# A change to a kernel

A Trainium2 kernel in raw Bass. Each change is traced through the code before it is run; then its result is given, and at the end why.

## The inputs

From the reference program:

~~~python
D_MODEL = 1024
BATCH = 1
SEQ = 512
DEPTH = 1
DEC_BATCH = 1
DEC_SEQ = 256
PAST_LEN = 128
A_HEADS = 4
A_HD = 64
A_VD = 2 * A_HD
A_ROT = A_HD // 4
A_THETA = 500000.0
Q_BLOCK = 128
R_HEADS = 4
R_DK = 64
R_DV = 2 * R_DK
R_CHUNK = 128
R_THETA = 10000.0
N_GROUPS = 4
EXPERTS_PER_GROUP = 8
N_EXPERTS = N_GROUPS * EXPERTS_PER_GROUP
TOP_K = 2
D_EXPERT = 512
EXPERT_BLOCK = 256
EPS = 1e-6
A_QK_W = A_HEADS * 2 * A_HD
A_V_W = A_HEADS * A_VD
R_QK_W = R_HEADS * R_DK
R_V_W = R_HEADS * R_DV
IN_WIDTHS = (A_QK_W, A_QK_W, A_V_W, R_QK_W, R_QK_W, R_V_W, R_V_W, D_MODEL, D_MODEL)
D_IN = sum(IN_WIDTHS)
kernel_name = 'hybrid_diffattn_retention_hmoe'
_drawn_inputs = setup_inputs
def setup_inputs(seed: int = 0) -> dict:
    key = jax.random.key(seed)
    ks = jax.random.split(key, 24)
    f32 = jnp.float32
    def nrm(k, shape, scale):
        return jax.random.normal(k, shape, f32) * scale
    base_decay = jnp.log(-jnp.log1p(-(2.0 ** (-5.0 - jnp.arange(R_HEADS, dtype=f32)))))
    return {
        'x_prompt': nrm(ks[0], (BATCH, SEQ, D_MODEL), 1.0),
        'x_sample': nrm(ks[1], (DEC_BATCH, DEC_SEQ, D_MODEL), 1.0),
        'attn_norm_g': 1.0 + nrm(ks[2], (DEPTH, D_MODEL), 0.02),
        'w_in': nrm(ks[3], (DEPTH, D_MODEL, D_IN), D_MODEL ** -0.5),
        'lam_q1': nrm(ks[4], (DEPTH, A_HD), 0.1),
        'lam_k1': nrm(ks[5], (DEPTH, A_HD), 0.1),
        'lam_q2': nrm(ks[6], (DEPTH, A_HD), 0.1),
        'lam_k2': nrm(ks[7], (DEPTH, A_HD), 0.1),
        'subln_g': 1.0 + nrm(ks[8], (DEPTH, A_VD), 0.02),
        'ret_decay_f': base_decay[None, :] + nrm(ks[9], (DEPTH, R_HEADS), 0.05),
        'ret_decay_b': base_decay[None, :] + nrm(ks[10], (DEPTH, R_HEADS), 0.05),
        'w_pa': nrm(ks[11], (DEPTH, A_V_W, D_MODEL), A_V_W ** -0.5),
        'w_pb': nrm(ks[12], (DEPTH, R_V_W, D_MODEL), R_V_W ** -0.5),
        'w_out': nrm(ks[13], (DEPTH, D_MODEL, D_MODEL), D_MODEL ** -0.5),
        'ffn_norm_g': 1.0 + nrm(ks[14], (DEPTH, D_MODEL), 0.02),
        'w_rg': nrm(ks[15], (DEPTH, D_MODEL, N_GROUPS), D_MODEL ** -0.5),
        'b_rg': nrm(ks[16], (DEPTH, N_GROUPS), 0.01),
        'w_re': nrm(ks[17], (DEPTH, N_GROUPS, D_MODEL, EXPERTS_PER_GROUP), D_MODEL ** -0.5),
        'b_re': nrm(ks[18], (DEPTH, N_GROUPS, EXPERTS_PER_GROUP), 0.01),
        'w1': nrm(ks[19], (DEPTH, N_EXPERTS, D_MODEL, D_EXPERT), D_MODEL ** -0.5),
        'w3': nrm(ks[20], (DEPTH, N_EXPERTS, D_MODEL, D_EXPERT), D_MODEL ** -0.5),
        'w2': nrm(ks[21], (DEPTH, N_EXPERTS, D_EXPERT, D_MODEL), D_EXPERT ** -0.5),
        'final_norm_g': 1.0 + nrm(ks[22], (D_MODEL,), 0.02),
    }
def setup_inputs(seed=0):
    import zlib
    import numpy as np
    out = dict(_drawn_inputs(seed))
    spreads = {}
    factors = {'subln_g': 2.948,
     'b_rg': 15.713,
     'b_re': 7.74,
     'final_norm_g': 22.544,
     'ffn_norm_g': 2.703}
    for name, (base, spread) in spreads.items():
        noise = np.random.default_rng([zlib.crc32(name.encode()), seed]).standard_normal(out[name].shape)
        drawn = base * np.exp(spread * noise) if base else spread * noise
        out[name] = jnp.asarray(drawn.astype(out[name].dtype))
    for name, factor in factors.items():
        out[name] = (out[name] * factor).astype(out[name].dtype)
    return out
~~~

## The kernel

This version passes the check below. Parts that the changes do not touch are left out, as marked.

~~~python
from contextlib import ExitStack
import concourse.bass as bass
from concourse import mybir
F32 = mybir.dt.float32
F32R = mybir.dt.float32r
I32 = mybir.dt.int32
U32 = mybir.dt.uint32
ALU = mybir.AluOpType
ACT = mybir.ActivationFunctionType
AX = mybir.AxisListType
P = 128
D = 1024
KC = D // P
# ... lines 14 to 32 left out
KB = 1024
RELW = 7 * P
PIECE = 2048
RAWS = 6
HLS = 4
ZP = 2 * NCH
PP = 8
PRE = ZP + PP
# ... lines 41 to 47 left out
    _c[_name] = (_n, _n + _w)
    _n += _w
NCST = _n
def constants():
    import numpy as np
    t = np.zeros((P, NCST), np.float32)
    def put(name, v):
        a, b = _c[name]
        t[:, a:b] = v
    i = np.arange(P)
    put("ident", np.eye(P))
    put("tri", (i[:, None] < i[None, :]).astype(np.float32))
    put("ones", 1.0)
    put("rel", np.arange(RELW)[None, :] - 3 * P - i[:, None])
    for rot, theta, cn, sn in ((16, 500000.0, "cosA", "sinA"), (64, 10000.0, "cosR", "sinR")):
        inv = np.float32(theta) ** (-np.arange(0, rot, 2, dtype=np.float32) / np.float32(rot))
        inv = inv.astype(np.float32)
        ang = (np.arange(512, dtype=np.float32)[:, None] * inv[None, :]).astype(np.float32)
        for f, n in ((np.cos, cn), (np.sin, sn)):
            v = f(ang.astype(np.float64)).astype(np.float32).reshape(4, P, rot // 2)
            put(n, v.transpose(1, 0, 2).reshape(P, -1))
    e = np.arange(NE)
    put("e128", e * CAP)
    put("grank", NG - np.arange(NG))
    put("erank", EPG - e % EPG)
    put("iota", np.arange(P))
    put("thr", CAP * np.arange(1, MAXB))
    put("quart", QR * np.arange(1, 4))
    put("tok", i[:, None] + P * np.arange(NT)[None, :])
    return t
def hybrid_layer(nc, A):
    ctx = ExitStack()
    base = (nc.sbuf_base + 63) // 64 * 64
    RAW_O, HL_O, D_O, E_O = 0, 48 * KB, 112 * KB, 160 * KB
# ... lines 82 to 87 stand in the diff
    xTl = at("xTl", D_O + 24 * KB, [P, KC, T], F32R)
    oTh = [at(f"oTh{b}", D_O + b * 12 * KB, [P, H, T], F32R) for b in range(2)]
    oTl = [at(f"oTl{b}", D_O + (2 + b) * 12 * KB, [P, H, T], F32R) for b in range(2)]
    mTh = [at(f"mTh{s}", D_O + s * 4 * KB, [P, KC, P], F32R) for s in range(2)]
    mTl = [at(f"mTl{s}", D_O + 8 * KB + s * 4 * KB, [P, KC, P], F32R) for s in range(2)]
    x2 = at("x2", D_O + 16 * KB, [P, NT, D])
    CST_O = E_O
    cst = at("cst", CST_O, [P, NCST])
    W_O = CST_O + (NCST * 4 + 63) // 64 * 64
    off = [W_O]
    def small(name, shape, dt=F32):
        n = 4
        for s in shape[1:]:
            n *= s
        t = at(name, off[0], shape, dt)
        off[0] += (n + 31) // 32 * 32
        return t
    gn1 = small("gn1", [P, KC])
    ssq = small("ssq", [P, 32])
    rstd = small("rstd", [P, 32])
    rs_a = small("rs_a", [P, 32])
    gsub = small("gsub", [P, 1])
    lamv = small("lamv", [P, 4])
    decay = small("decay", [P, 8])
    mx = small("mx", [P, 2, 2])
    nm = small("nm", [P, 2, 2])
    sume = small("sume", [P, 2, 2])
    rc = small("rc", [P, 2, 2])
    gates = small("gates", [P, 2, NT])
    slotf = small("slotf", [P, 2, NT])
    sloti = small("sloti", [P, 2, NT], U32)
    idxt = small("idxt", [P, NB + 1], I32)
    gq = small("gq", [P, 4, NT, NG])
    v6 = small("v6", [P, 9, NT])
# ... lines 122 to 127 left out
    F_O = off[0]
# ... lines 129 to 138 left out
    zqk = [at("zqk0", F_O, [P, 4, 1024]), at("zqk1", RAW_O, [P, 2, 1024])]
    zr = [at("zr0", F_O + 16 * KB, [P, 4, 512]), at("zr1", RAW_O + 8 * KB, [P, 2, 512])]
    zv = [at("zv0", HL_O + 24 * KB, [P, 4, 512]), at("zv1", RAW_O + 12 * KB, [P, 2, 512])]
    zvr = [at("zvr0", HL_O + 32 * KB, [P, 4, 512]), at("zvr1", RAW_O + 16 * KB, [P, 2, 512])]
    zgr = [at("zgr0", HL_O + 40 * KB, [P, 4, 512]), at("zgr1", RAW_O + 20 * KB, [P, 2, 512])]
# ... lines 144 to 147 left out
    wdec = at("wdec", RAW_O + 32 * KB, [P, H, RELW])
# ... lines 149 to 152 left out
    oun = [at("oun0", F_O + 20 * KB, [P, 4, 512]), at("oun1", RAW_O, [P, 2, 512])]
    yun = [at("yun0", F_O + 28 * KB, [P, 4, 512]), at("yun1", RAW_O + 4 * KB, [P, 2, 512])]
# ... lines 155 to 171 left out
    run = at("run", D_O + 7 * KB + 128, [P, 2, NE // 2 + NE])
    first = at("first", D_O + 7 * KB + 512, [P, NE])
    last_row = at("last_row", D_O + 7 * KB + 640, [P, NE])
    bt = at("bt", D_O + 8 * KB, [P, (MAXB - 1) * NE])
    sbf = at("sbf", D_O + 9 * KB + 640, [P, 2, 2, NT])
    Bt = at("Bt", D_O + 10 * KB, [P, 2 * NT, NB + 1])
    Rt = at("Rt", D_O + 12 * KB + 512, [P, NT, P])
    XT_O = D_O
    eTh = at("eTh", XT_O, [P, KC, P], F32R)
    eTl = at("eTl", XT_O + 4 * KB, [P, KC, P], F32R)
    hTh = at("hTh", XT_O + 8 * KB, [P, 4, P], F32R)
    hTl = at("hTl", XT_O + 10 * KB, [P, 4, P], F32R)
    sg = at("sg", XT_O + 12 * KB, [P, 512])
    hh = at("hh", XT_O + 14 * KB, [P, 512])
    xg = at("xg", XT_O + 40 * KB, [P, D])
    ystage = at("ystage", XT_O + 44 * KB, [P, D])
    ehi = whi + [at(f"whi{s}", F_O + s % 4 * 8 * KB, [P, PIECE], F32R) for s in (4, 5)]
    elo = wlo + [at(f"wlo{s}", F_O + (2 + s % 4) * 8 * KB, [P, PIECE], F32R) for s in (4, 5)]
    ya = [[at(f"ya{t}{k}", RAW_O + (2 * t + k) * 4 * KB, [P, D]) for k in range(2)] for t in range(NT)]
    gf = at("gf", HL_O, [P, D])
    yo = [at(f"yo{t}", HL_O + (1 + t) * 4 * KB, [P, D]) for t in range(NT)]
    fj = [at(f"fj{s}", HL_O + (7 + s) * 4 * KB, [P, D]) for s in range(2)]
    ps = [ctx.enter_context(nc.psum_tensor(f"ps{i}", [P, 512], F32)) for i in range(8)]
    def C(name):
        a, b = _c[name]
        return cst[:, a:b]
    ident = C("ident")
    z_d = nc.dram_tensor("z_scratch", [T, D_IN], F32, kind="Internal").ap()
    xn_d = nc.dram_tensor("xn_scratch", [T, D], F32, kind="Internal").ap()
    y_d = nc.dram_tensor("y_scratch", [NB * CAP, D], F32, kind="Internal").ap()
    def sem(name):
        return ctx.enter_context(nc.semaphore(name))
    with ctx:
        s_cst = sem("s_cst")
# ... lines 206 to 211 stand in the diff
        s_pe = sem("s_pe")
        s_sq = sem("s_sq")
        s_dv = sem("s_dv")
        s_rstd1 = sem("s_rstd1")
        s_xs = sem("s_xs")
        s_nT = sem("s_nT")
        s_nth = sem("s_nth")
        s_ntc = sem("s_ntc")
        s_ntl = sem("s_ntl")
        s_zmm = sem("s_zmm")
        s_zev = sem("s_zev")
        s_zst = [sem(f"s_zst{s}") for s in range(4)]
        s_zlq = [sem(f"s_zlq{s}") for s in range(2)]
        s_zlv = [sem(f"s_zlv{s}") for s in range(2)]
        s_decay = sem("s_decay")
        s_lame = sem("s_lame")
        s_warg = sem("s_warg")
        s_wexp = sem("s_wexp")
        s_gsub = sem("s_gsub")
        s_rotv = sem("s_rotv")
        s_rotp = sem("s_rotp")
        s_pl = sem("s_pl")
        s_osq = sem("s_osq")
        s_sg = sem("s_sg")
        s_silu = sem("s_silu")
        s_rstd2 = sem("s_rstd2")
        s_ony = sem("s_ony")
        s_qT = sem("s_qT")
        s_qTc = sem("s_qTc")
        s_sc = sem("s_sc")
        s_sc0 = sem("s_sc0")
        s_mx = sem("s_mx")
        s_ex = sem("s_ex")
        s_a = sem("s_a")
# ... lines 246 to 318 left out
        e_w = {"w1": A["w1"][0].rearrange("e (p c) f -> e p (c f)", c=KC),
               "w3": A["w3"][0].rearrange("e (p c) f -> e p (c f)", c=KC),
               "w2": A["w2"][0].rearrange("e (p c) n -> e p (c n)", c=4)}
# ... lines 322 to 324 left out
        def rest_done(eng, e, j):
            if j == 1:
                eng.wait_ge(s_lo1, e + 1)
            else:
                eng.wait_ge(s_lo, 5 * e + (PRE + j + (j == 0)))
        def expert_of(eng, b):
            return eng.value_load(served[0:1, bass.ds(b, 1)], min_val=0, max_val=NE)
# ... lines 332 to 334 left out
        def rotary(eng, link, v, half, cs, sn, tmp):
# ... lines 336 to 343 left out
            eng.tensor_tensor(x1, r[0], r[1], ALU.subtract)
            link(eng.tensor_tensor(x2_, r[2], r[3], ALU.add))
        @block.sync
        def _(sp):
# ... lines 348 to 356 left out
            def z_piece(i, j):
                c = bass.ds(i * 1024 + (j // 2) * 512, 512)
                sp.dma_start(raw[j][:, :].rearrange("p (c n) -> p c n", n=512),
                             w_in[:, 4 * (j % 2):4 * (j % 2) + 4, c]).then_inc(s_raw[j], 16)
# ... lines 361 to 367 left out
            def z_pieces(i):
                for j in range(4):
                    sp.wait_ge(s_lo, 4 * i + (j - 3))
# ... lines 371 to 386 left out
            sp.wait_ge(s_lo, ZP)
# ... lines 388 to 392 left out
            def p_piece(p):
                slot = (3 + p) % RAWS
                dst = raw[slot][:, :].rearrange("p (c n) -> p c n", n=512)
                if p < 4:
                    src = w_pab[p % 2][:, :, (p // 2) * 512:(p // 2) * 512 + 512]
                else:
                    q = p - 4
                    src = w_out[:, 4 * (q % 2):4 * (q % 2) + 4, (q // 2) * 512:(q // 2) * 512 + 512]
                sp.dma_start(dst, src).then_inc(s_raw[slot], 16)
# ... lines 402 to 409 left out
                sp.wait_ge(s_zst[k], 16 * NCH * NT // 4)
            sp.wait_ge(s_rm, 24)
            p_piece(1)
            p_piece(2)
            sp.wait_ge(s_oTl, 8)
            gate_half(0)
            gate_half(1)
            sp.wait_ge(s_ry, 24)
            sp.wait_ge(s_o, 24)
            sp.wait_ge(s_silu, 2)
            p_piece(4)
            p_piece(5)
            gate_half(2)
            sp.wait_ge(s_oT, 16)
            p_piece(3)
            for k in range(3, 2 * NT):
                gate_half(k)
                if k in (4, 6):
                    p = 4 + k // 2
                    sp.wait_ge(s_lo, ZP + p - 5)
                    p_piece(p)
            sp.wait_ge(s_mgd, 2 * NT)
            sp.wait_ge(s_ys, 16 * NZ)
            sp.dma_start(g2[:, :], A["ffn_norm_g"].partition_broadcast(P)[:, 0, :]).then_inc(s_rp, 16)
            sp.dma_start(wrt[:, :, 0:NG], A["w_rg"][0].rearrange("(p c) g -> p c g", c=KC)).then_inc(s_rp, 16)
            for g in range(NG):
                sp.dma_start(wrt[:, :, NG + g * EPG:NG + (g + 1) * EPG],
                             A["w_re"][0, g].rearrange("(p c) e -> p c e", c=KC)).then_inc(s_rp, 16)
            sp.dma_start(brt[:, 0:NG], A["b_rg"].partition_broadcast(P)[:, 0, :]).then_inc(s_rp, 16)
            sp.dma_start(brt[:, NG:NG + NE],
                         A["b_re"].rearrange("a g e -> a (g e)").partition_broadcast(P)[:, 0, :]).then_inc(s_rp, 16)
            for t in range(NT):
                if t == 0:
                    sp.wait_ge(s_mgd, 2 * NT)
                else:
# ... lines 445 to 455 stand in the diff
                e_pieces(e)
            sp.wait_ge(s_md, 1)
            sp.dma_start(gf[:, :], A["final_norm_g"].rearrange("(a n) -> a n", a=1).partition_broadcast(P)[:, 0, :]).then_inc(s_gf, 16)
            for t in (0, 1, 3, 4, 2, 5):
                if t < 3:
                    sp.wait_ge(s_yf, t + 1)
                else:
                    sp.wait_ge(s_yl, t - 2)
                sp.dma_start(o_tiles[t], yo[t][:, :]).then_inc(s_out, 16)
            sp.wait_ge(s_out, 16 * NT)
        @block.tensor
        def _(pe):
            def split_mm(out, ah, al, bh, bl, first, last):
                pe.matmul(out, ah, bh, start=first, stop=False)
                pe.matmul(out, ah, bl, start=False, stop=False)
                return pe.matmul(out, al, bh, start=False, stop=last)
            def input_columns(t):
                pe.wait_ge(s_xs, t + 1)
                for j in range(2):
                    n = 2 * t + j
                    if n >= 4:
                        pe.wait_ge(s_ntc, n - 3)
                    for c in range(4):
                        mm = pe.transpose(ps[4 + n % 4][:, c * P:(c + 1) * P],
                                          xin[:, t, 4 * j + c::KC], ident)
                    mm.then_inc(s_nT, 1)
            pe.wait_ge(s_cst, 16)
            input_columns(0)
            input_columns(1)
            def z_chunk(i, m):
                for t in range(NT):
                    if isinstance(i, int) and m == 0:
                        pe.wait_ge(s_nth, 2 * t + 2)
                        pe.wait_ge(s_ntl, 2 * t + 2)
                    bank = ps[(6 * m + t) % 4]
# ... lines 491 to 493 left out
                    for j in range(2):
                        s = 2 * m + j
                        if t == 0:
                            pe.wait_ge(s_lo, 4 * i + (s + 1))
# ... lines 498 to 512 left out
            def to_columns(s):
                for g in range(12):
# ... lines 515 to 519 left out
                    for t in range(SEQ_NT[s]):
                        src = zqk[s][:, t, g * P:(g + 1) * P] if g < 8 else zr[s][:, t, (g - 8) * P:(g - 7) * P]
                        mm = pe.transpose(ps[4 + 2 * (g % 2)][:, t * P:(t + 1) * P], src, ident)
# ... lines 523 to 541 left out
            def attend(s, i0):
                nt = SEQ_NT[s]
                S = nt * P
# ... lines 545 to 617 left out
            for n in range(4 * NT):
# ... lines 619 to 627 left out
                if t == 0:
                    pe.wait_ge(s_lo, ZP + m + 1)
# ... lines 630 to 662 left out
            for t in range(NT):
# ... lines 664 to 666 left out
                for n in range(2):
                    if t >= 1:
                        pe.wait_ge(s_x2, 2 * t + n - 1)
                    for j in range(2):
                        p = 2 * n + j
                        if t == 0:
                            pe.wait_ge(s_lo, ZP + 4 + p + 1)
# ... lines 674 to 711 left out
            def e_block(b, last):
                e = expert_of(pe, b)
                pe.wait_ge(s_eTl, 2 * b + 2)
                for m in range(2):
                    for j in range(2):
                        q = 2 * m + j
                        rest_done(pe, e, q)
                        for k in range(4):
                            c = 4 * j + k
                            mm = split_mm(ps[m][:, :], eTh[:, c, :], eTl[:, c, :],
                                          ehi[q][:, k * 512:(k + 1) * 512], elo[q][:, k * 512:(k + 1) * 512],
# ... lines 723 to 736 left out
                for j in range(2):
                    q = 4 + j
                    rest_done(pe, e, q)
                    parts = [(k, n, slice(k * D + n * 512, k * D + n * 512 + 512)) for k in range(2) for n in range(2)]
                    for k, n, w in parts:
                        c = 2 * j + k
                        pe.matmul(ps[6 + n][:, :], hTh[:, c, :], ehi[q][:, w], start=(c == 0), stop=False)
                        pe.matmul(ps[6 + n][:, :], hTh[:, c, :], elo[q][:, w], start=False, stop=False)
                    if j == 0:
                        pe.wait_ge(s_hTl, b + 1)
                    for k, n, w in parts:
                        c = 2 * j + k
                        mm = pe.matmul(ps[6 + n][:, :], hTl[:, c, :], ehi[q][:, w], start=False, stop=(c == 3))
# ... lines 750 to 754 left out
            pe.sem_inc(s_h1, 2)
            pe.sem_inc(s_hT, 1)
            pe.sem_inc(s_y, 1)
# ... lines 758 to 761 left out
        def _(act):
            def hi_piece(slot_raw, use, slot, freed=None):
                act.wait_ge(s_raw[slot_raw], 16 * use)
                if freed is not None:
                    act.wait_ge(*freed)
                act.activation(ehi[slot][:, :], raw[slot_raw][:, :], ACT.Copy).then_inc(s_hi, 1)
# ... lines 768 to 777 left out
            def input_hi(t):
                for n in (2 * t, 2 * t + 1):
                    act.wait_ge(s_ntc, n + 1)
                    act.activation(xTh[:, 4 * (n % 2):4 * (n % 2) + 4, t * P:(t + 1) * P],
                                   junk[:, (n % 2) * 512:(n % 2 + 1) * 512].rearrange("p (c k) -> p c k", k=P),
                                   ACT.Copy).then_inc(s_nth, 1)
# ... lines 784 to 787 left out
            hi_piece(0, 1, 0)
# ... lines 789 to 791 left out
            hi_piece(1, 1, 1)
# ... lines 793 to 804 left out
            def z_out(i, m, t):
# ... lines 806 to 810 left out
                act.activation(zst[k][:, :], ps[k][:, :], ACT.Copy).then_inc(s_zev, 1)
            def z_step(i, last=False):
                first = isinstance(i, int) and i == 0
                for m in range(2):
                    for t in range(NT):
                        z_out(i, m, t)
                        if t in (0, 2):
                            j = t // 2
                            if m == 0:
                                hi_piece(2 + j, i + 1, 2 + j,
                                         None if first else (s_zmm, 12 * i) if j else (s_pe, 2 * i))
                            elif not last:
                                hi_piece(j, i + 2, j, (s_zmm, 12 * i + 6) if j else (s_pe, 2 * i + 1))
# ... lines 824 to 830 left out
            def columns_out(s):
                S = SEQ_NT[s] * P
                for g in range(12):
# ... lines 834 to 837 left out
                    act.activation(dst, ps[4 + 2 * (g % 2)][:, 0:S], ACT.Copy).then_inc(s_qTc, 1)
            n_sq = [0]
            def square(src, col):
# ... lines 841 to 844 left out
                act.activation(sqj[:, q % 4, :], src, ACT.Square, accum_out=ssq[:, col:col + 1]).then_inc(s_osq, 1)
            def attend(s, i0):
                nt = SEQ_NT[s]
                S = nt * P
                i1 = i0 + H * nt
                def exps(n):
# ... lines 851 to 853 left out
                    for c in range(2):
                        src = ps[2 * (n % 2) + c][:, 0:S] if s == 0 else ps[n % 2][:, c * S:(c + 1) * S]
                        e = act.activation(prob[n % 2][:, c, 0:S], src, ACT.Exp,
# ... lines 857 to 868 left out
                for n in range(i0, i1):
# ... lines 870 to 882 left out
                    act.activation(attT[n % 2][:, 0:S], ps[4][:, 0:S], ACT.Copy).then_inc(s_aTc, 1)
                    if s == 1 and n > i0:
                        columns_hi(0, n - i0 - 1)
                    if s == 1 and n == i0 + 4:
                        act.wait_ge(s_o, 16)
                        act.wait_ge(s_ry, 16)
                        hi_piece(3, 6, P_HI[0])
# ... lines 890 to 896 left out
                    v = oun[s][:, t, h * VD:(h + 1) * VD]
                    o = act.mul(v, v, rstd[:, 4 * t + h:4 * t + h + 1])
                o.then_inc(s_on, 1)
            def columns_hi(s, q):
                b, h = q // H, q % H
                act.wait_ge(s_oT, 8 * s + q + 1)
                cols = slice(SEQ_T0[s] * P, (SEQ_T0[s] + SEQ_NT[s]) * P)
                act.activation(oTh[b][:, h, cols], ps[O_BANK[s][h]][:, 0:SEQ_NT[s] * P], ACT.Copy,
                               scale=gsub[:, 0:1] if b == 0 else 1.0).then_inc(s_oTh, 1)
            columns_out(0)
            attend(0, 0)
            columns_out(1)
            attend(1, 16)
            columns_hi(0, 7)
            def gate(k):
                act.wait_ge(s_gl[k % 2], 16 * (k // 2 + 1))
                act.activation(gat[k % 2][:, :, :], gat[k % 2][:, :, :], ACT.Sigmoid).then_inc(s_sgm, 1)
            def merge_hi(p):
                hi_piece((3 + p) % RAWS, (6, 1, 1, 6, 6, 6, 7, 2)[p], P_HI[p % 4],
                         (s_gs, (p // 2 - 1) * 2 * NT - (p + 1) % 2) if p >= 4 else None)
            act.wait_ge(s_o, 24)
            act.wait_ge(s_ry, 24)
            merge_hi(1)
            for h in range(H):
                normalise(1, h)
            gate(0)
            gate(1)
            for q in range(2 * H):
                columns_hi(1, q)
            merge_hi(2)
            gate(2)
            gate(3)
            merge_hi(3)
            for k in range(4, 2 * NT):
                gate(k)
# ... lines 932 to 939 stand in the diff
                    act.wait_ge(s_mT, n + 1)
                    if t >= 2:
                        act.wait_ge(s_w, 2 * (t - 1))
                    act.activation(mTh[t % 2][:, 4 * j:4 * j + 4, :].rearrange("p c k -> p (c k)"),
                                   ps[4 + n % 2][:, :], ACT.Copy).then_inc(s_mTh, 1)
            def route_copy(t):
                for j in range(2):
                    act.wait_ge(s_rTm, 2 * t + j + 1)
                    if t >= 1:
                        act.wait_ge(s_lg, t)
                    act.activation(rT[:, 4 * j:4 * j + 4, :].rearrange("p c k -> p (c k)"),
                                   ps[j][:, :], ACT.Copy).then_inc(s_rTc, 1)
            merged_hi(0)
            merge_hi(6)
            merge_hi(7)
            for t in range(NT):
                if t + 1 < NT:
                    merged_hi(t + 1)
                if t >= 1:
                    route_copy(t - 1)
                act.wait_ge(s_x2, 2 * t + 2)
                if t >= 2:
                    act.wait_ge(s_rst[t % 2], 16 * (t // 2))
                    act.wait_ge(s_rTm, 2 * (t - 1))
                act.activation(rrow[t % 2][:, :], x2[:, t, :], ACT.Square, accum_out=ssq[:, t:t + 1]).then_inc(s_sq2, 1)
            route_copy(NT - 1)
            for j in range(6):
                e_hi0(j)
            act.wait_ge(s_re, 1)
            act.activation(gq[:, 1, :, :], gq[:, 0, :, :], ACT.Exp).then_inc(s_re, 1)
            act.activation(v6[:, 3, :], v6[:, 2, :], ACT.Exp).then_inc(s_re, 1)
            act.wait_ge(s_nb, 1)
            nb = act.value_load(nbi[0:1, 0:1], min_val=NE, max_val=NB)
            def x_hi(n, j):
                act.wait_ge(s_eT, n * 2 + (j + 1))
                act.activation(eTh[:, 4 * j:4 * j + 4, :].rearrange("p c k -> p (c k)"), ps[2 + j][:, :],
                               ACT.Copy).then_inc(s_eTh, 1)
# ... lines 977 to 983 stand in the diff
                    e, e1 = expert_of(act, b), expert_of(act, b + 1)
                def next_pieces(js):
                    if not last:
                        with act.If(e1 > e):
                            for j in js:
                                e_hi(b + 1, e1, j)
                next_pieces((0,))
                act.wait_ge(s_h1, 2 * b + 3)
                act.wait_ge(s_h, b + 1)
                act.activation(sg[:, :], ps[0][:, :], ACT.Sigmoid).then_inc(s_sgm, 1)
                next_pieces((1,))
                act.wait_ge(s_hT, b + 2)
                act.wait_ge(s_y, b + 1)
                act.activation(hTh[:, :, :].rearrange("p c k -> p (c k)"), ps[4][:, :], ACT.Copy).then_inc(s_hTh, 1)
                if not last:
                    x_hi(b + 1, 0)
                    x_hi(b + 1, 1)
                next_pieces((2, 3, 4))
                act.wait_ge(s_y, b + 2)
                act.wait_ge(s_ys, 16 * b + 16 * NZ)
                for n in range(2):
                    act.activation(ystage[:, n * 512:(n + 1) * 512], ps[6 + n][:, :], ACT.Copy).then_inc(s_yc, 1)
                next_pieces((5,))
            x_hi(0, 0)
            x_hi(0, 1)
            act.sem_inc(s_yc, 2)
            with act.Fori(0, nb - 1) as b:
                e_block(b, last=False)
            e_block(nb - 1, last=True)
            for t in range(NT):
                act.wait_ge(s_c2, t + 1)
                if t >= 2:
                    act.wait_ge(s_sq3, t - 1)
                act.activation(fj[t % 2][:, :], x2[:, t, :], ACT.Square, accum_out=ssq[:, t:t + 1]).then_inc(s_sq3, 1)
# ... lines 1018 to 1021 left out
        def _(dve):
# ... lines 1023 to 1027 left out
            def lo_piece(slot_raw, slot, q, slot_hi=None):
                dve.wait_ge(s_hi, q)
                hi = ehi[slot if slot_hi is None else slot_hi]
                dve.tensor_tensor(elo[slot][:, :], raw[slot_raw][:, :], hi[:, :].bitcast(F32),
                                  ALU.subtract).then_inc(s_lo, 1)
# ... lines 1033 to 1046 left out
            dve.sem_inc(s_lame, 1)
            dve.wait_ge(s_lame, 2)
            link(dve.tensor_tensor(lamv[:, 0:1], lamv[:, 3:4], lamv[:, 2:3], ALU.subtract))
            link(dve.tensor_scalar(lamv[:, 0:1], lamv[:, 0:1], -LAM_INIT, None, ALU.add))
            link(dve.tensor_scalar(gsub[:, :], gsub[:, :], 1.0 - LAM_INIT, None, ALU.mult))
            dve.sem_inc(s_gsub, 1)
# ... lines 1053 to 1059 left out
            dve.sem_inc(s_rstd1, 1)
# ... lines 1061 to 1070 left out
            def input_columns(t):
                input_gain(2 * t)
                input_gain(2 * t + 1)
                for n in (2 * t, 2 * t + 1):
                    dve.wait_ge(s_nth, n + 1)
                    sl = (slice(None), slice(4 * (n % 2), 4 * (n % 2) + 4), slice(t * P, (t + 1) * P))
                    dve.tensor_tensor(xTl[sl], half_columns(n), xTh[sl].bitcast(F32), ALU.subtract).then_inc(s_ntl, 1)
            lo_piece(0, 0, 1)
            input_columns(0)
            lo_piece(1, 1, 2)
# ... lines 1081 to 1083 left out
            dve.sem_inc(s_rstd1, 1)
            for t in range(2, NT):
                input_columns(t)
            for j in range(2, 4):
                lo_piece(j, j, j + 1)
            def z_lo(i):
                for j in range(4):
                    lo_piece(j, j, 4 * i + (j + 1))
# ... lines 1092 to 1095 left out
            dve.sem_inc(s_warg, 1)
# ... lines 1097 to 1107 left out
            dve.sem_inc(s_rotv, 1)
            def attend(s, i0):
                nt = SEQ_NT[s]
                S = nt * P
# ... lines 1112 to 1169 left out
            def norms(s):
# ... lines 1171 to 1173 left out
                dve.sem_inc(s_rstd2, 1)
# ... lines 1175 to 1185 left out
            def columns_lo(s, q):
# ... lines 1187 to 1189 left out
                dve.scalar_tensor_tensor(out=oTl[b][:, h, cols], in0=ps[O_BANK[s][h]][:, 0:SEQ_NT[s] * P],
                                         scalar=gsub[:, 0:1] if b == 0 else 1.0,
                                         in1=oTh[b][:, h, cols].bitcast(F32),
                                         op0=ALU.mult, op1=ALU.subtract).then_inc(s_oTl, 1)
            def merge_lo(p):
                lo_piece((3 + p) % RAWS, P_LO[p % 4], ZP + p + 1, P_HI[p % 4])
# ... lines 1196 to 1204 left out
            dve.wait_ge(s_lo, ZP + 1)
# ... lines 1206 to 1233 left out
            def merged_lo(t):
                for j in range(2):
                    n = 2 * t + j
                    dve.wait_ge(s_mTh, n + 1)
                    dve.tensor_tensor(mTl[t % 2][:, 4 * j:4 * j + 4, :].rearrange("p c k -> p (c k)"),
                                      ps[4 + n % 2][:, :],
                                      mTh[t % 2][:, 4 * j:4 * j + 4, :].rearrange("p c k -> p (c k)").bitcast(F32),
                                      ALU.subtract).then_inc(s_mTl, 1)
# ... lines 1242 to 1263 left out
            def choose(a, b):
# ... lines 1265 to 1273 left out
                link(dve.tensor_tensor(g[:, 0, :, :], grp, b4(v[:, 0, :]), ALU.subtract))
# ... lines 1275 to 1299 left out
            dve.sem_inc(s_Ab, 1)
            link(dve.memset(run[:, :, :], 0.0))
            link(dve.tensor_tensor(v6[:, 2, :], v6[:, 6, :], v6[:, 5, :], ALU.subtract))
            dve.sem_inc(s_re, 1)
# ... lines 1304 to 1316 left out
            link(dve.tensor_tensor(first[:, :], incl, nov[:, :], ALU.subtract))
# ... lines 1318 to 1330 left out
            link(dve.scalar_tensor_tensor(out=last_row[:, :], in0=here.to_broadcast([P, NE]), scalar=float(CAP),
                                          in1=first[:, :], op0=ALU.mult, op1=ALU.subtract))
            link(dve.tensor_scalar(t2[:, 0, :], last_row[:, :], 0.0, None, ALU.is_ge))
            link(dve.tensor_reduce(bcol[:, 2:3], t2[:, 0, :], AX.X, ALU.add))
            link(dve.tensor_scalar(bcol[:, 0:1], bcol[:, 2:3], -1.0, None, ALU.add))
            link(dve.tensor_tensor(last_row[:, :], cnt, last_row[:, :], ALU.subtract))
            link(dve.scalar_tensor_tensor(out=t2[:, 1, :], in0=C("e128"), scalar=1.0 / CAP, in1=bcol[:, 0:1].to_broadcast([P, NE]),
                                          op0=ALU.mult, op1=ALU.is_equal))
            link(dve.tensor_tensor(t2[:, 1, :], t2[:, 1, :], last_row[:, :], ALU.mult))
            link(dve.tensor_reduce(bcol[:, 3:4], t2[:, 1, :], AX.X, ALU.add))
            link(dve.tensor_tensor(bcol[:, 4:7], bcol[:, 3:4].to_broadcast([P, 3]), C("quart"), ALU.is_gt))
            link(dve.tensor_reduce(bcol[:, 1:2], bcol[:, 4:7], AX.X, ALU.add))
            dve.sem_inc(s_bc, 1)
            for q in range(2 * NT):
                k, t = q // NT, q % NT
                if q >= NT:
                    dve.wait_ge(s_tbm, q - NT + 1)
                dve.tensor_scalar(Rt[:, t, :], C("iota"), sbf[:, 1, k, t:t + 1], None, ALU.is_equal)
                dve.tensor_scalar(Bt[:, q, :], C("iota")[:, 0:NB + 1], sbf[:, 0, k, t:t + 1],
                                  C("tok")[:, t:t + 1], ALU.is_equal, ALU.mult).then_inc(s_tb, 1)
            link(dve.tensor_scalar(nbi[:, 0:1], run[0:1, a, Z0 + NE - 1:Z0 + NE], float(NE), None, ALU.add))
            dve.wait_ge(s_br, 1)
            dve.tensor_copy(served[:, :], ps[5][0:1, 0:NB + 1])
            link(dve.tensor_copy(quarters[:, :], ps[5][0:1, P:P + NB + 1]))
            dve.wait_ge(s_tbm, 2 * NT)
            link(dve.tensor_copy(idxt[:, :], ps[4][:, 0:NB + 1]))
            dve.sem_inc(s_nb, 1)
            dve.wait_ge(s_re, 3)
            link(dve.tensor_reduce(v6[:, 7, :], gq[:, 1, :, :], AX.X, ALU.add))
            link(dve.tensor_scalar(v6[:, 8, :], v6[:, 3, :], 1.0, None, ALU.add))
            link(dve.tensor_tensor(v6[:, 7, :], v6[:, 7, :], v6[:, 8, :], ALU.mult))
            link(dve.reciprocal(gates[:, 0, :], v6[:, 7, :]))
            link(dve.tensor_tensor(gates[:, 1, :], gates[:, 0, :], v6[:, 3, :], ALU.mult))
            nb = dve.value_load(nbi[0:1, 0:1], min_val=NE, max_val=NB)
            def x_lo(n, j):
                dve.wait_ge(s_eTh, n * 2 + (j + 1))
                dve.tensor_tensor(eTl[:, 4 * j:4 * j + 4, :].rearrange("p c k -> p (c k)"), ps[2 + j][:, :],
# ... lines 1368 to 1374 stand in the diff
                    with dve.If(e1 > e):
                        e_lo(e1, 0)
                dve.wait_ge(s_sgm, b + (2 * NT + 1))
                dve.wait_ge(s_hT, b + 1)
                dve.tensor_tensor(hh[:, :], ps[0][:, :], sg[:, :], ALU.mult).then_inc(s_h13, 1)
                dve.wait_ge(s_h13, b + 1)
                dve.wait_ge(s_h1, 2 * b + 4)
                dve.tensor_tensor(hh[:, :], ps[1][:, :], hh[:, :], ALU.mult).then_inc(s_h, 1)
                dve.wait_ge(s_hTh, b + 1)
                dve.tensor_tensor(hTl[:, :, :].rearrange("p c k -> p (c k)"), ps[4][:, :],
                                  hTh[:, :, :].rearrange("p c k -> p (c k)").bitcast(F32),
                                  ALU.subtract).then_inc(s_hTl, 1)
                if not last:
                    x_lo(b + 1, 0)
                    x_lo(b + 1, 1)
                    with dve.If(e1 > e):
                        for j in (2, 3, 4, 5):
                            e_lo(e1, j)
            dve.wait_ge(s_lo, PRE + 3)
            dve.wait_ge(s_rst[0], 16 * NT // 2)
            for j in range(4, 6):
                e_lo(0, j)
            x_lo(0, 0)
            x_lo(0, 1)
            dve.sem_inc(s_h, 1)
            with dve.Fori(0, nb - 1) as b:
                e_block(b, last=False)
            e_block(nb - 1, last=True)
            def last_norm(a, b):
                dve.wait_ge(s_sq3, b)
                rsqrt(a, b, D, link)
                dve.sem_inc(s_rstd3, 1)
            for t in range(NT):
                dve.wait_ge(s_g1[t], 32)
# ... lines 1409 to 1420 left out
        def _(pool):
            def z_store(i, u):
                pool.wait_ge(s_zev, 12 * i + (u + 1))
                pool.dma_start(z_d[(u % 6) * P:(u % 6 + 1) * P, bass.ds(i * 1024 + (u // 6) * 512, 512)],
                               zst[u % 4][:, :]).then_inc(s_zst[u % 4], 16)
            with pool.Fori(0, NCH // 2) as i:
                for u in range(12):
                    z_store(i, u)
            n_link = [0]
            def link(ins):
                n_link[0] += 1
                ins.then_inc(s_pl, 1)
                pool.wait_ge(s_pl, n_link[0])
            def rotary_r(s, t):
                for k in range(2):
                    rotary(pool, link, zr[s][:, t, k * 256:(k + 1) * 256].rearrange("p (g d) -> p g d", d=HD), 32,
                           C("cosR")[:, t * 32:(t + 1) * 32], C("sinR")[:, t * 32:(t + 1) * 32], rt_p)
            def silu_steps(s):
                pool.wait_ge(s_sg, s + 1)
                pool.tensor_tensor(silu[s][:, :, :], silu[s][:, :, :], zgr[s][:, :, :], ALU.mult).then_inc(s_silu, 1)
            silu_steps(0)
            pool.wait_ge(s_zlq[1], 32)
            pool.wait_ge(s_warg, 1)
            for t in range(2):
                rotary(pool, link, zqk[1][:, t, :].rearrange("p (g d) -> p g d", d=HD), 8,
                       C("cosA")[:, t * 8:(t + 1) * 8], C("sinA")[:, t * 8:(t + 1) * 8], rt_p)
                rotary_r(1, t)
            pool.sem_inc(s_rotp, 1)
            silu_steps(1)
            pool.memset(zrow[:, :], 0.0).then_inc(s_zr, 1)
            pool.wait_ge(s_zr, 1)
            by_quarter = y_d.rearrange("(e q r) n -> q e (r n)", q=4, r=QR)
            for q, e0, e1 in ZEROS:
                pool.dma_start(by_quarter[q, e0:e1].rearrange("e (p c) -> p e c", c=256),
                               zrow[:, :].unsqueeze(1).to_broadcast([P, e1 - e0, 256])).then_inc(s_ys, 16)
            pool.wait_ge(s_hi, ZP + 1)
            pool.tensor_tensor(elo[P_LO[0]][:, :], raw[3][:, :], ehi[P_HI[0]][:, :].bitcast(F32),
                               ALU.subtract).then_inc(s_lo, 1)
            for t in range(NT):
                pool.wait_ge(s_rr, t + 1)
# ... lines 1461 to 1467 stand in the diff
            pool.wait_ge(s_nb, 1)
            nb = pool.value_load(nbi[0:1, 0:1], min_val=NE, max_val=NB)
            def rows_in(n):
                pool.indirect_dma_start(out=xg[0:n, :], out_offset=None, in_=xn_d,
                                        in_offset=bass.IndirectOffsetOnAxis(ap=idxb[0:n, 0:1], axis=0)).then_inc(s_gx, 16)
            def gather(b):
                pool.tensor_copy(idxb[:, :], idxt[:, bass.ds(b, 1)]).then_inc(s_ic, 1)
                pool.wait_ge(s_ic, b + 1)
                pool.sem_inc(s_idx, 1)
                if isinstance(b, int) and b == 0:
                    rows_in(CAP)
                else:
                    q = pool.value_load(quarters[0:1, bass.ds(b, 1)], min_val=0, max_val=3)
                    for k in range(4):
                        with pool.If(q == k):
                            rows_in((k + 1) * QR)
            def store(b):
                pool.wait_ge(s_yc, 2 * b + 4)
                q = pool.value_load(quarters[0:1, bass.ds(b, 1)], min_val=0, max_val=3)
                for k in range(4):
                    n = (k + 1) * QR
                    with pool.If(q == k):
                        pool.dma_start(y_d[bass.ds(b * CAP, n), :], ystage[0:n, :]).then_inc(s_ys, 16)
            gather(0)
            pool.wait_ge(s_eT, 2)
            gather(1)
            with pool.Fori(0, nb - 1) as b:
# ... lines 1495 to 1501 stand in the diff
                store(b)
            store(nb - 1)
            pool.wait_ge(s_ys, 16 * nb + 16 * NZ)
            pool.wait_ge(s_gx, 16 * nb + 16)
            pool.sem_inc(s_md, 1)
            for t in range(NT):
                for k in range(2):
                    pool.indirect_dma_start(out=ya[t][k][:, :], out_offset=None, in_=y_d,
                                            in_offset=bass.IndirectOffsetOnAxis(ap=sloti[:, k, t:t + 1], axis=0)
                                            ).then_inc(s_g1[t], 16)
            pool.wait_ge(s_gf, 16)
            for t in range(3):
                pool.wait_ge(s_ym, t + 1)
                pool.tensor_tensor(yo[t][:, :], yo[t][:, :], gf[:, :], ALU.mult).then_inc(s_yf, 1)
_INS = ['x_prompt', 'x_sample', 'attn_norm_g', 'w_in', 'lam_q1', 'lam_k1', 'lam_q2', 'lam_k2', 'subln_g',
        'ret_decay_f', 'ret_decay_b', 'w_pa', 'w_pb', 'w_out', 'ffn_norm_g', 'w_rg', 'b_rg', 'w_re', 'b_re',
        'w1', 'w3', 'w2', 'final_norm_g']
_OUTS = [('y_prompt', (1, 512, D)), ('y_sample', (1, 256, D))]
def kernel(**inputs):
    import numpy as _np
    import concourse.bacc as _bacc
    from concourse import mybir as _mybir
    from concourse.bass_utils import run_bass_kernel_spmd as _run
    nc = _bacc.Bacc("TRN2", target_bir_lowering=False, num_devices=1)
    arrays, aps = {}, {}
    for name in _INS + ["consts"]:
        a = constants() if name == "consts" else _np.ascontiguousarray(inputs[name])
        arrays[f"in_{name}"] = a
        aps[name] = nc.dram_tensor(f"in_{name}", a.shape, _mybir.dt.from_np(a.dtype), kind="ExternalInput").ap()
    for name, shape in _OUTS:
        aps[name] = nc.dram_tensor(f"out_{name}", shape, _mybir.dt.float32, kind="ExternalOutput").ap()
    hybrid_layer(nc, aps)
    r = _run(nc, [arrays], core_ids=[0])
    return tuple(r.results[0][f"out_{name}"] for name, _ in _OUTS)
~~~

## The check

Each version is built for the chip and then run in the instruction-level simulator with its race detector on. The run must end, and the outputs must be finite and agree with the reference within bounds. A version can fail by a data race, a semaphore race, a deadlock, NaN or inf, wrong values, a read of memory that it has not written, or a refusal by the build. The simulator fills memory that was never written with NaN and refuses most reads of bytes that still belong to an earlier tile.

## Change 1, to the kernel above

~~~diff
--- before.py
+++ after.py
@@ -82,6 +82,7 @@
     def at(name, off, shape, dt=F32):
         return nc.alloc_sbuf_tensor_at(name, shape, dt, offset=base + off)
     raw = [at(f"raw{s}", RAW_O + s * 8 * KB, [P, PIECE]) for s in range(RAWS)]
+    pair = [at(f"pair{k}", RAW_O + k * 16 * KB, [P, 2 * PIECE]) for k in range(3)]
     whi = [at(f"whi{s}", HL_O + s * 8 * KB, [P, PIECE], F32R) for s in range(HLS)]
     wlo = [at(f"wlo{s}", HL_O + (HLS + s) * 8 * KB, [P, PIECE], F32R) for s in range(HLS)]
     xTh = at("xTh", D_O, [P, KC, T], F32R)
@@ -206,6 +207,8 @@
         s_par = sem("s_par")
         s_x = [sem(f"s_xt{t}") for t in range(NT)]
         s_raw = [sem(f"s_raw{s}") for s in range(RAWS)]
+        s_first = sem("s_first")
+        s_pair = [sem(f"s_pair{k}") for k in range(3)]
         s_hi = sem("s_hi")
         s_lo = sem("s_lo")
         s_lo1 = sem("s_lo1")
@@ -445,11 +448,13 @@
                     sp.wait_ge(s_x2, 2 * t)
                 sp.dma_start(xres[:, :], x_tiles[t]).then_inc(s_xr, 16)
             def e_pieces(e):
-                for j in range(6):
+                for k in range(3):
                     if not isinstance(e, int):
-                        rest_done(sp, e - 1, j)
-                    src = e_w[("w1", "w3", "w2")[j // 2]][bass.ds(e, 1), :, (j % 2) * PIECE:(j % 2 + 1) * PIECE]
-                    sp.dma_start(raw[j][:, :], src[0]).then_inc(s_raw[j], 16)
+                        if k == 0:
+                            rest_done(sp, e - 1, 0)
+                            sp.sem_inc(s_first, 1)
+                        rest_done(sp, e - 1, 2 * k + 1)
+                    sp.dma_start(pair[k][:, :], e_w[("w1", "w3", "w2")[k]][bass.ds(e, 1)][0]).then_inc(s_pair[k], 16)
             sp.wait_ge(s_lo, PRE)
             e_pieces(0)
             with sp.Fori(1, NE) as e:
@@ -932,8 +937,11 @@
                 if k == NT + 1:
                     merge_hi(4)
                     merge_hi(5)
+            def e_piece_hi(e, j):
+                act.wait_ge(s_pair[j // 2], 16 * e + 16)
+                act.activation(ehi[j][:, :], pair[j // 2][:, j % 2 * PIECE:(j % 2 + 1) * PIECE], ACT.Copy).then_inc(s_hi, 1)
             def e_hi0(j):
-                hi_piece(j, (7, 7, 7, 8, 3, 2)[j], j)
+                e_piece_hi(0, j)
             def merged_hi(t):
                 for j in range(2):
                     n = 2 * t + j
@@ -977,7 +985,8 @@
             def e_hi(b, e, j):
                 freed = ((s_pe, 3 * b + NCH), (s_h1, 2 * b + 1), (s_pe, 3 * b + (NCH + 1)),
                          (s_h1, 2 * b + 2), (s_pe, 3 * b + (NCH + 2)), (s_y, b + 1))[j]
-                hi_piece(j, e + (7, 7, 7, 8, 3, 2)[j], j, freed)
+                act.wait_ge(*freed)
+                e_piece_hi(e, j)
             def e_block(b, last):
                 act.activation(sdum[:, :], cst[:, 0:1], ACT.Sigmoid)
                 if not last:
@@ -1368,7 +1377,9 @@
                                   eTh[:, 4 * j:4 * j + 4, :].rearrange("p c k -> p (c k)").bitcast(F32),
                                   ALU.subtract).then_inc(s_eTl, 1)
             def e_lo(e, j):
-                lo_piece(j, j, 6 * e + (PRE + j + 1))
+                dve.wait_ge(s_hi, 6 * e + (PRE + j + 1))
+                dve.tensor_tensor(elo[j][:, :], pair[j // 2][:, j % 2 * PIECE:(j % 2 + 1) * PIECE],
+                                  ehi[j][:, :].bitcast(F32), ALU.subtract).then_inc(s_lo, 1)
             def e_block(b, last):
                 if not last:
                     e, e1 = expert_of(dve, b), expert_of(dve, b + 1)
@@ -1461,7 +1472,7 @@
                 pool.dma_start(xn_d[t * P:(t + 1) * P, :], rrow[t % 2][:, :]).then_inc(s_rst[t % 2], 16)
             for j in range(4):
                 pool.wait_ge(s_hi, PRE + j + 1)
-                pool.tensor_tensor(elo[j][:, :], raw[j][:, :], ehi[j][:, :].bitcast(F32),
+                pool.tensor_tensor(elo[j][:, :], pair[j // 2][:, j % 2 * PIECE:(j % 2 + 1) * PIECE], ehi[j][:, :].bitcast(F32),
                                    ALU.subtract).then_inc(s_lo1 if j == 1 else s_lo, 1)
             for k in range(2):
                 pool.wait_ge(s_rst[k], 16 * NT // 2)
@@ -1495,7 +1506,7 @@
                 e, e1 = expert_of(pool, b), expert_of(pool, b + 1)
                 with pool.If(e1 > e):
                     pool.wait_ge(s_hi, 6 * e1 + (PRE + 2))
-                    pool.tensor_tensor(elo[1][:, :], raw[1][:, :], ehi[1][:, :].bitcast(F32),
+                    pool.tensor_tensor(elo[1][:, :], pair[0][:, PIECE:2 * PIECE], ehi[1][:, :].bitcast(F32),
                                        ALU.subtract).then_inc(s_lo1, 1)
                 pool.wait_ge(s_eT, 2 * b + 4)
                 gather(b + 2)
~~~

### Trace

1. The hunks in order.
- Hunk 1: adds `pair[k]`, three float32 tensors `[P, 2 * PIECE]` at `RAW_O + k * 16 * KB`.
- Hunk 2: adds semaphores `s_first` and `s_pair[0..2]`.
- Hunk 3 (SP): `e_pieces` issues three DMAs into `pair[k]` in place of six into `raw[j]`; each adds 16 to `s_pair[k]`. The waits become `rest_done` 0 and 1 for k=0, 3 for k=1, 5 for k=2, with `sp.sem_inc(s_first, 1)` between the first two.
- Hunk 4 (ScalarE): `e_piece_hi` waits on `s_pair[j // 2] >= 16 * e + 16`, copies half of `pair` into `ehi[j]`, increments `s_hi`.
- Hunk 5 (ScalarE): `e_hi` waits on `freed`, then calls `e_piece_hi`.
- Hunk 6 (VectorE): `e_lo` reads `pair` in place of `raw`; same `s_hi` wait, same `s_lo` increment.
- Hunks 7 and 8 (GpSimd): the subtractions for expert 0 (j = 0..3) and for piece 1 of later experts read `pair`.

2. Bytes. A row of `pair[k]` is 4096 × 4 = 16 KiB, covering `raw[2k]` and `raw[2k+1]`. The three end at 48 KiB, which is `HL_O`, so no new space is taken. Half `j % 2` of `pair[j // 2]` is the old `raw[j]`, byte for byte.

3. Shapes and values. `w1` and `w3` as `e p (c f)` with c = 8, f = 512 give 4096 per partition; `w2` gives 4 × 1024 = 4096. `[bass.ds(e, 1)][0]` is `[128, 4096]` float32, matching `pair[k][:, :]`. No cast occurs, which the SP queue requires, and the row is contiguous. Old piece j took columns `(j % 2) * PIECE` onward of matrix `j // 2`; the new slices take the same columns. ScalarE, VectorE and GpSimd operands are all SBUF.

4. First write under the new name. `e_pieces(0)` follows `sp.wait_ge(s_lo, PRE)`. That count is 2·NCH z pieces plus 8 merge pieces, each incremented by a subtraction reading `raw` after its `s_hi` wait, so all hi and lo reads of `raw` for those pieces have completed. The aliases `zqk1`, `oun1`, `wdec` and the others precede `s_mgd`, `s_o` and `s_ry`, on which SP has already waited. Readers of `pair` all sit behind `s_pair` (ScalarE) or behind `s_hi` (the others), so each byte is written as `pair` before it is read as `pair`.

5. `s_pair` counts. Expert e's DMA brings `s_pair[k]` to 16(e+1): 16 for e=0, 32 for e=1, 512 for e=31, and ScalarE waits for exactly `16 * e + 16`. Can two DMAs be in flight on one semaphore? The Trainium skill, DMA: Bandwidth & Descriptors, warns that such sharing lets a wait pass early. The DMA for e waits on a lo piece of e−1 from the same pair, which followed a hi copy, which waited on the full 16e. One DMA per semaphore is in flight.

6. The `s_lo` ledger. Each expert adds five to `s_lo` (j = 0, 2, 3, 4, 5) and one to `s_lo1`. `rest_done(e, j)` waits for `5e + PRE + j + (j == 0)`: PRE+1, +2, +3, +4, +5 for j = 0, 2, 3, 4, 5 at e=0, and PRE+6 to PRE+10 at e=1. This agrees with `dve.wait_ge(s_lo, PRE + 3)` before `e_lo(0, 4)`. The change leaves the increments as they were.

7. Removed waits: `rest_done(sp, e-1, 2)` and `rest_done(sp, e-1, 4)`. Does the DMA into `pair[1]` overwrite the first half while lo piece 2 still reads it? It waits for `5(e-1) + PRE + 3`, the third increment of expert e−1. No increment of expert e for j ≥ 2 can come first, since those need this DMA. An increment from lo piece 0 of expert e could, because `pair[0]` was issued just before. For e−1 ≥ 1, all of these are on VectorE, whose queue is strict FIFO by the Trainium skill, PSUM — Partial Sum Buffer, and `e_lo(e, 0)` is issued after `e_lo(e-1, 2..5)`. The count is a total of completions in order 0, 2, 3, so the third implies piece 2 is done. Likewise +5 covers piece 4 for `pair[2]`.

8. The trip e=1, where expert 0's pieces 0 to 3 run on GpSimd. Increments PRE+1 to PRE+3 come from GpSimd pieces 0, 2, 3. VectorE cannot increment before `dve.wait_ge(s_lo, PRE + 3)`, so reaching PRE+3 takes all three GpSimd completions, whatever their order. `pair[1]` for expert 1 is thus behind both its readers. PRE+5 needs VectorE pieces 4 and 5, which precede `e_lo(1, 0)` in its queue. ScalarE's reads of each half precede the lo pieces through `s_hi` at `PRE + j + 1`.

9. `pair[0]` for expert e needs both halves of e−1 free. `rest_done(sp, e-1, 0)` covers the first half and `s_lo1 >= e` the second; both are kept. At e=1: `s_lo >= PRE+1` and `s_lo1 >= 1`. At e=31: `s_lo >= PRE+151`, `s_lo1 >= 31`. `s_first` is incremented on SP only and no printed line waits on it, so no wait can be met wrongly through it; it ends at 31.

10. Deadlock? The DMA of `pair[0]` for e now also needs lo piece 1 of e−1. In the block b where `e1 = e-1 > e_prev`, ScalarE's `next_pieces((1,))` waits for `s_h1 >= 2b+1` and `s_pair[0]`, and GpSimd then waits on `s_hi >= 6*e1 + PRE + 2` at the head of trip b. Nothing here depends on expert e's data. ScalarE's hi piece 2 of e needs `pair[1]` of e, which needs lo 3 of e−1, issued by VectorE in an earlier block. Hi piece 4 needs lo 5 of e−1, from the same earlier block; hi 5 of e−1 waits on `s_y >= b+1` and is issued at the end of that block. Every DMA for e depends only on work of blocks before the one that consumes it, and SP issues k in the order consumed. For e=0, `e_hi0(0..5)` needs only the three unconditional DMAs.

11. Other users of `s_raw` and of these bytes. No expert-stage wait on `s_raw` remains among the printed lines; `merge_hi` counts concern earlier DMAs. `ya` aliases the region and is written after `s_md`, which follows `s_ys >= 16*nb + 16*NZ`; the last store follows the last block's matmuls, and those waited on `rest_done(pe, e, q)` for all six pieces. That the last block serves expert 31 is consistent with SP loading all NE experts and `nb >= NE`; part of the routing that fixes it is left out. `hi_piece` and `lo_piece` are still used elsewhere and unchanged.

12. Weighing. Bytes, shapes, counts and values match, and no cycle appears. The riskiest new access is the DMA into `pair[1]` overwriting the half read by lo piece 2 with its own wait dropped; `rest_done(sp, e - 1, 2 * k + 1)` closes it, with `dve.wait_ge(s_lo, PRE + 3)` closing the GpSimd trip. A residual risk is the detector's view of the aliasing between `raw` and `pair`. The forecast is a pass.

Verdict before the run: it passes the check (chance of passing: 85 in 100).

### Result

The version passed the check. It also gave the right result on a Trainium2 chip.

## Why change 1 passed

A near version read memory that it had not written, or went out of bounds:

~~~text
RuntimeError: Attempt to read data for sbuf tensor raw0_49 (id: 6) accessed memory that's potentially conflicting with
  - pair0_55 (line 83, 
~~~

From that version to this one:

~~~diff
--- before.py
+++ after.py
@@ -208,4 +208,5 @@
         s_x = [sem(f"s_xt{t}") for t in range(NT)]
         s_raw = [sem(f"s_raw{s}") for s in range(RAWS)]
+        s_first = sem("s_first")
         s_pair = [sem(f"s_pair{k}") for k in range(3)]
         s_hi = sem("s_hi")
@@ -450,5 +451,7 @@
                 for k in range(3):
                     if not isinstance(e, int):
-                        rest_done(sp, e - 1, 2 * k)
+                        if k == 0:
+                            rest_done(sp, e - 1, 0)
+                            sp.sem_inc(s_first, 1)
                         rest_done(sp, e - 1, 2 * k + 1)
                     sp.dma_start(pair[k][:, :], e_w[("w1", "w3", "w2")[k]][bass.ds(e, 1)][0]).then_inc(s_pair[k], 16)
@@ -937,5 +940,5 @@
             def e_piece_hi(e, j):
                 act.wait_ge(s_pair[j // 2], 16 * e + 16)
-                act.activation(ehi[j][:, :], raw[j][:, :], ACT.Copy).then_inc(s_hi, 1)
+                act.activation(ehi[j][:, :], pair[j // 2][:, j % 2 * PIECE:(j % 2 + 1) * PIECE], ACT.Copy).then_inc(s_hi, 1)
             def e_hi0(j):
                 e_piece_hi(0, j)
@@ -1375,5 +1378,7 @@
                                   ALU.subtract).then_inc(s_eTl, 1)
             def e_lo(e, j):
-                lo_piece(j, j, 6 * e + (PRE + j + 1))
+                dve.wait_ge(s_hi, 6 * e + (PRE + j + 1))
+                dve.tensor_tensor(elo[j][:, :], pair[j // 2][:, j % 2 * PIECE:(j % 2 + 1) * PIECE],
+                                  ehi[j][:, :].bitcast(F32), ALU.subtract).then_inc(s_lo, 1)
             def e_block(b, last):
                 if not last:
@@ -1468,5 +1473,5 @@
             for j in range(4):
                 pool.wait_ge(s_hi, PRE + j + 1)
-                pool.tensor_tensor(elo[j][:, :], raw[j][:, :], ehi[j][:, :].bitcast(F32),
+                pool.tensor_tensor(elo[j][:, :], pair[j // 2][:, j % 2 * PIECE:(j % 2 + 1) * PIECE], ehi[j][:, :].bitcast(F32),
                                    ALU.subtract).then_inc(s_lo1 if j == 1 else s_lo, 1)
             for k in range(2):
@@ -1502,5 +1507,5 @@
                 with pool.If(e1 > e):
                     pool.wait_ge(s_hi, 6 * e1 + (PRE + 2))
-                    pool.tensor_tensor(elo[1][:, :], raw[1][:, :], ehi[1][:, :].bitcast(F32),
+                    pool.tensor_tensor(elo[1][:, :], pair[0][:, PIECE:2 * PIECE], ehi[1][:, :].bitcast(F32),
                                        ALU.subtract).then_inc(s_lo1, 1)
                 pool.wait_ge(s_eT, 2 * b + 4)
~~~

The change holds because the bytes that the DMA now writes as `pair[k]` are also read as `pair[k]`. `pair[0]` covers 16 KiB at `RAW_O`, the bytes of `raw[0]` and `raw[1]`. After `sp.dma_start(pair[k][:, :], ...)` those bytes belong to `pair`.

The near version had the same DMA but kept `raw[j][:, :]` in its readers. The message names `raw0_49` as the tensor read and `pair0_55` as the conflict, but no instruction. The reader is likely `act.activation(ehi[j][:, :], raw[j][:, :], ACT.Copy)` for expert 0, j = 0, since the GpSimd and VectorE readers of `raw[0]` wait on the `s_hi` increment of that copy.

The rule comes from the message and the check's description: most reads are refused when their bytes were last written under another tensor. Here all four readers take a half of `pair`: `pair[j // 2][:, j % 2 * PIECE:(j % 2 + 1) * PIECE]` in three places and `pair[0][:, PIECE:2 * PIECE]` in the fourth. The first read sits behind `act.wait_ge(s_pair[j // 2], 16 * e + 16)`.

In the kernel before the change the `raw[j]` reads were protected by `sp.dma_start(raw[j][:, :], src[0])`, which wrote under the same name. Both names address the same bytes, so the near version's reads would likely be harmless on a chip (not run).

The trace in hindsight. Step 4 decided it: each byte is written as `pair` before it is read as `pair`. Step 12 listed the alias only as a residual risk, yet the near version failed there.

Step 10 has two false counts, because block b calls `e_hi(b + 1, e1, j)`. "waits for `s_h1 >= 2b+1`" should be 2b+3. "waits on `s_y >= b+1`" should be b+2. Neither creates a cycle.

Step 4's ordering of `zqk1`, `oun1` and `wdec`, and step 11's last expert, rested on left-out lines. The pass settles the alias doubt and shows that the race detector accepts the waits of steps 7 to 9.

To carry over. When a change moves a DMA's destination to a new SBUF tensor laid over the bytes of an old one, list every reader of those bytes on every engine. Check that each reads under the name last written, because the simulator refuses most reads through the old name.
